# A change to a kernel

A Trainium2 kernel in raw Bass. Each change is traced through the code before it is run; then its result is given, and at the end why.

## The inputs

From the reference program:

~~~python
D_MODEL = 1024
BATCH = 1
SEQ = 512
DEPTH = 2
GRID_W = 64
CTX_LEN = 256
N_MIXERS = 2
N_ATTN_LAYERS = (DEPTH + N_MIXERS - 1) // N_MIXERS
N_RET_LAYERS = DEPTH // N_MIXERS
HEAD_DIM = 64
N_HEADS = D_MODEL // HEAD_DIM
N_KV_HEADS = N_HEADS // 4
GQA_GROUP = N_HEADS // N_KV_HEADS
WINDOW = 128
ATTN_BLOCK = 128
ATTN_PROJ = (N_HEADS + 2 * N_KV_HEADS) * HEAD_DIM
RET_HEADS = D_MODEL // 256
RET_QK_DIM = D_MODEL // RET_HEADS
RET_V_DIM = 2 * D_MODEL // RET_HEADS
RET_VWIDTH = 2 * D_MODEL
RET_CHUNK = 128
RET_PROJ = 2 * D_MODEL + 2 * RET_VWIDTH
D_FF = -(-8 * D_MODEL // (3 * 256)) * 256
ROPE_BASE = 10000.0
EPS = 1e-6
NEG_INF = -1e30
N_GROUPS = 4
GROUP_W = D_MODEL // N_GROUPS
HEADS = 4
HEAD_DIM_2 = GROUP_W // HEADS
CHUNK = 128
DIFF_QK = HEAD_DIM_2 // 2
ROT_HALF = DIFF_QK // 2
ROPE_THETA = 10000.0
Q_BLOCK = 128
D_FF_2 = 2816
G_AU, G_AV, G_BX, G_BB, G_BC, G_CF, G_DQ, G_DK, G_DV = range(9)
IN_COLS = 9 * GROUP_W
KV_COL0 = G_DK * GROUP_W
def setup_inputs(seed=0):
    out = dict(first_inputs(seed))
    for name, value in second_inputs(seed + 1).items():
        if name != "x":
            out[name + "_2"] = value
    return out
def setup_inputs(seed=0):
    import zlib
    import numpy as np
    out = dict(_drawn_inputs(seed))
    spreads = {}
    factors = {'norm1_g': 6.986,
     'norm2_g': 5.839,
     'attn_q_norm': 8.0,
     'attn_k_norm': 8.0,
     'attn_sink': 8.0,
     'ret_gn_g': 8.0,
     'norm1_g_2': 5.331,
     'norm2_g_2': 26.606,
     'gmlp_bs_2': 64.0,
     'lambda_q1_2': 41.89,
     'lambda_k1_2': 5.937,
     'lambda_q2_2': 119.643,
     'lambda_k2_2': 8.0,
     'subln_g_2': 200.0,
     'final_g_2': 23.787,
     'gmlp_ws_2': 2.704}
    for name, (base, spread) in spreads.items():
        noise = np.random.default_rng([zlib.crc32(name.encode()), seed]).standard_normal(out[name].shape)
        drawn = base * np.exp(spread * noise) if base else spread * noise
        out[name] = jnp.asarray(drawn.astype(out[name].dtype))
    for name, factor in factors.items():
        out[name] = (out[name] * factor).astype(out[name].dtype)
    return out
~~~

## The kernel

This version passes the check below. Parts that the changes do not touch are left out, as marked.

~~~python
from contextlib import ExitStack
import concourse.bass as bass
from concourse import mybir
import numpy as np
ALU = mybir.AluOpType
ACT = mybir.ActivationFunctionType
F32 = mybir.dt.float32
F32R = mybir.dt.float32r
BF16 = mybir.dt.bfloat16
AX = mybir.AxisListType.X
P = 128
D = 1024
KT = D // P
S = 512
L = 256
T = S + L
# ... lines 17 to 19 left out
FC = FT // CH
# ... lines 21 to 26 left out
ALL = ((0, S, 0), (S, T, 1))
# ... lines 28 to 41 left out
    def up(self, name, event, by=1):
        h = self.handle(name)
        self.n[name] += by
        self.values[name, event] = self.n[name]
        return h, by
# ... lines 47 to 49 left out
def plan_units():
    units, first = [], {}
    def add(key, tensor, indices, n):
# ... lines 53 to 59 left out
    add(("out", 0), "wo0", range(KT), UNIT)
    ffn(0)
    add("ret", "wret", range(64), UNIT)
    ffn(1)
    for l in (2, 3):
        add(("zin", l), f"zin{l}", range(18), UNIT)
        add(("out", l), f"zout{l}", range(KT), UNIT)
        ffn(l)
    return units, first
class Memory:
    def __init__(self, nc, ctx):
        self.nc, self.top = nc, (nc.sbuf_base + 63) // 64 * 64
# ... lines 72 to 77 stand in the diff
        self.top += 8 * T - 16 * L
        self.WR = [t(f"WR{s}", [P, DUNIT]) for s in range(2)]
        self.WH = [t(f"WH{s}", [P, DUNIT], F32R) for s in range(2)]
        self.WL = [t(f"WL{s}", [P, DUNIT], F32R) for s in range(2)]
# ... lines 82 to 93 left out
        self.PS = [ctx.enter_context(nc.psum_tensor(f"PS{b}", [P, 1024], F32)) for b in range(4)]
# ... lines 95 to 98 left out
        self.top = stage
        self.attention()
        self.top = stage
        self.feed_forward()
        self.top = stage
        self.retention()
        self.top = stage
# ... lines 106 to 113 left out
    def first_ada(self):
        self.AR0 = []
        for i, at in enumerate(FIRST_ADA):
            self.top = at
            self.AR0.append(self.tile(f"AR0{i}", [P, 4, 512]))
        self.top = FIRST_ADA[1] + 4 * 2048
        self.EV0 = self.tile("EV0", [P, 512])
    def feed_forward(self):
        t = self.tile
        self.WK = [t(f"WK{i}", [P, T]) for i in range(3)]
        top = self.top
# ... lines 125 to 128 left out
        self.top = top
# ... lines 130 to 132 left out
    def attention(self):
# ... lines 134 to 137 left out
        top = self.top
# ... lines 139 to 148 left out
        self.top = top
# ... lines 150 to 157 left out
    def retention(self):
# ... lines 159 to 171 left out
        self.rON = t("rON", [P, P])
        self.rGG = t("rGG", [P, 16])
        self.rDS = self.rO[:].rearrange("p a b -> p (a b)")[:, 0:NU]
# ... lines 175 to 182 stand in the diff
        self.SLG = t("SLG", [P, 1])
# ... lines 184 to 209 stand in the diff
    return t[:, a:b, :].rearrange("p a b -> p (a b)")
def segments(l):
    return ALL if l in (0, 2) else IMG
HEADS = 6 * 16
# ... lines 214 to 221 stand in the diff
    return bank(ps, 4 + m // 2)[:, L * (m % 2):L * (m % 2) + L]
def keys(b):
    if b > 3:
        return [0, 1]
    return [1 + b] * (b > 0) + [2 + b, 0, 1] + [3 + b] * (b < 3)
def runs(tiles):
    out = []
    for at, k in enumerate(tiles):
# ... lines 230 to 236 left out
def ada_slots():
    at, v = {}, 0
    for ch in range(CH):
        for j in range(FC):
            at["up", ch, j] = (v, v + 1)
            v += 2
        if ch == 0:
            for m in range(NV - 2 * FT):
                at["down", ch, m] = (v,)
                v += 1
# ... lines 247 to 260 stand in the diff
                for a, b, _ in segs:
# ... lines 262 to 271 stand in the diff
                    for a, b, _ in segs:
                        mm = PE.matmul(dst[v][:, a:b], w[(u + v) % 2][:, k * P:(k + 1) * P], h[:, k, a:b],
                                       start=(k == 0 and i == 0), stop=(k == KT - 1 and i == 2))
                if k == KT - 1:
                    mm.then_inc(*on.up("product", u + v))
    def product_rows(u, nk, k0, width, tiles, dst, first, last, ready=None, paired=False):
        PE.wait_ge(*on("w_lo", u))
        for at in range(nk * len(tiles)):
            k, m = (at // len(tiles), tiles[at % len(tiles)]) if ready else (at % nk, tiles[at // nk])
            if ready and m == tiles[0]:
                PE.wait_ge(*on(ready[0], (*ready[1:], k0 + k)))
            for i, (h, w) in enumerate(((HH, WH), (HH, WL), (HL, WH))):
                mm = PE.matmul(dst(m), h[:, k0 + k, m * P:(m + 1) * P], w[u % 2][:, k * width:(k + 1) * width],
                               start=(first and k == 0 and i == 0 and not (paired and m % 2)),
                               stop=(last and k == nk - 1 and i == 2 and not (paired and m % 2 == 0)))
        mm.then_inc(*on.up("product", u))
# ... lines 288 to 304 left out
    def mean_square(tag, segs):
        for i, t in enumerate((M.WK[2], M.WK[1])):
            PE.wait_ge(*(on("squared", (tag, KT - 1)) if i else on("square_summed", (tag, KT - 2))))
            for a, b, _ in segs:
                mm = PE.matmul(PS[2][:, a:b], M.ONE[:, :], t[:, a:b], start=(i == 0), stop=(i == 1))
        mm.then_inc(*on.up("mean_square", tag))
    def project(l, segs, between=None):
# ... lines 312 to 320 stand in the diff
        for ch in range(CH):
            up, down = FIRST["up", l, ch], FIRST["down", l, ch]
            for j in range(FC):
                jj = ch * FC + j
                if j:
                    free = (gate, (l, jj - 1)), ("up_taken", (l, jj - 1))
                elif ch:
                    free = ("x_down", (l, 0, KT - 2)), ("x_down", (l, 0, KT - 1))
                else:
                    free = None, None
# ... lines 331 to 335 left out
            for m in range(KT):
                after = (None, ("up_taken", (l, (ch + 1) * FC - 1)), (gate, (l, (ch + 1) * FC - 1)))[m] if m < 3 else \
                    ("x_down", (l, ch, m - 2))
                product(down + m, PS[m % 2 if m else 2], (M.DH, M.DL), FC, segs, after, ("d_lo", l, ch) if m == 0 else None)
    def attention():
# ... lines 341 to 362 left out
        for step in range(HEADS + LAG + 2):
# ... lines 364 to 387 left out
            if i >= 0 and i % 2 == 0:
# ... lines 389 to 393 left out
                tiles = keys(b)
# ... lines 395 to 400 left out
    def retention():
        vb = [bank(PS, m) for m in range(6)]
        for h in range(4):
            u = FIRST["ret"] + 16 * h
            after = ("r_out", (h - 1, 3)) if h else None
# ... lines 406 to 450 left out
            for n in range(4):
                half = n % 2
                PE.wait_ge(*on("w_lo", u + 12 + n))
                if n > 1:
                    PE.wait_ge(*on("r_out", (h, n - 2)))
                for v in range(2):
                    for k in range(4):
                        if n == 0 and v == 0:
                            PE.wait_ge(*on("y_lo", (h, k)))
                        for i, (wt, y) in enumerate(((WH, M.rYH), (WH, M.rYL), (WL, M.rYH))):
# ... lines 461 to 464 left out
    def mixers(l):
        segs = segments(l)
        n, nt = segs[-1][1], segs[-1][1] // P
        u = FIRST["zin", l]
        place = lambda m: row_place(PS, m)
# ... lines 470 to 476 stand in the diff
                for t in (1, 0):
                    for h in (2 * t, 2 * t + 1):
                        for m in range(nt):
# ... lines 480 to 517 stand in the diff
            if j < len(heads):
                q, h, nm, m0 = heads[j]
                if j == 0:
                    PE.wait_ge(*on("roped", (l, 3)))
                w, c0 = nm * P, m0 * P
                rows = [slice(64 * (h % 2) + 32 * mp, 64 * (h % 2) + 32 * mp + 32) for mp in range(2)]
                for a in range(0, w, 512):
                    e = min(w, a + 512)
                    for mp, r in enumerate(rows):
                        if j and a == 0:
                            PE.wait_ge(*on("d_max", (l, j - 1, mp)))
                        mm = PE.matmul(PS[mp][:, a:e], M.Z[r, 10 + h // 2, q * P:(q + 1) * P], M.DK[r, h // 2, c0 + a:c0 + e],
# ... lines 530 to 563 stand in the diff
        return square_sums
    PE.wait_ge(*on("c_ready", 0))
    for nb in range(A0):
        ada_sum(0, nb, M.AR0[2 * (nb % 2):2 * (nb % 2) + 2], before_part(0, nb))
        ada_turn(0, nb, M.EV0)
        if nb == A0 - 2:
            mean_square("0a", ALL)
    attention()
    project(0, ALL)
    mean_square("0b", ALL)
# ... lines 574 to 584 left out
def scalar_program(AC, M, on, FIRST, UNITS):
    PS, X, HH, MOD = M.PS, M.X, M.HH, M.MOD
    COPY, SQUARE, IDENT, EXP = ACT.Copy, ACT.Square, ACT.Identity, ACT.Exp
    def refill(u):
        if u >= len(UNITS):
            return
        n = UNITS[u][2]
        AC.wait_ge(*on(f"load{u % 2}", u))
        if u > 1:
            AC.wait_ge(*on("product", u - 2))
        AC.activation(M.WH[u % 2][:, 0:n], M.WR[u % 2][:, 0:n], COPY).then_inc(*on.up("w_hi", u))
    def ada_copy(l, nb, ev):
# ... lines 597 to 599 left out
        AC.activation(ev, M.acc, COPY).then_inc(*on.up("ada_copied", (l, nb)))
    def rsqrt(tag, dst, var, tmp, ready):
        AC.wait_ge(*on(*ready))
        AC.activation(dst, var, ACT.Abs_reciprocal_sqrt, bias=M.EPSC[:, 0:1]).then_inc(*on.up("rsqrt", tag))
        AC.wait_ge(*on("rsqrt", tag))
        AC.activation(tmp, dst, SQUARE, scale=0.5 ** 0.5).then_inc(*on.up("rsqrt_half", tag))
# ... lines 606 to 675 left out
    def attention():
        u = FIRST["qkv"]
        for n in range(10):
# ... lines 679 to 693 left out
            dst = M.aQ[:, n, S:T] if n < 8 else M.aKF[:, 0:L]
# ... lines 695 to 710 left out
        def stack(b, g):
            own = slice(64 * g, 64 * g + 64)
            dst = M.aQS[b % 2][:].rearrange("p (t g) n -> p g t n", g=2)
# ... lines 714 to 720 left out
        for step in range(HEADS + LAG + 4):
# ... lines 722 to 745 left out
    def retention():
        vb = [bank(PS, m) for m in range(6)]
        for h in range(4):
# ... lines 749 to 766 left out
            for m in (0, 2, 4):
                AC.activation(M.rV[:, m, :], vb[m], COPY).then_inc(*on.up("rV", (h, m)))
            for e in range(4):
                d = PS[2 - e // 2][:, 512 * (e % 2):512 * (e % 2) + 512]
                AC.wait_ge(*on("r_values", (h, e)))
                AC.activation(M.rO[:, e, :], d, COPY).then_inc(*on.up("r_copied", (h, e)))
# ... lines 773 to 782 left out
            for e in range(4):
                AC.wait_ge(*on("y", (h, e)))
                AC.activation(M.rYH[:, e, :], M.rO[:, e, :], COPY).then_inc(*on.up("y_hi", (h, e)))
# ... lines 786 to 793 left out
    def mixers(l):
        segs = segments(l)
        n, nt = segs[-1][1], segs[-1][1] // P
        u = FIRST["zin", l]
        Z, T1, T2, GELU = M.Z, M.mT1, M.mT2, ACT.Gelu_apprx_tanh
# ... lines 799 to 801 left out
        for i in range(nt // 2):
            AC.activation(flat(M.AV, 2 * i, 2 * i + 2), bank(PS, 4 + i), GELU).then_inc(*on.up("av_gelu", (l, i)))
        AC.wait_ge(*on("av_gelu", (l, nt // 2 - 1)))
        for q, t in enumerate((T1, T2)):
# ... lines 806 to 861 stand in the diff
                for mp in range(2):
                    p = M.dP[mp][j % (3 - mp)][:, 0:w]
# ... lines 864 to 875 stand in the diff
            AC.activation(N[t][:, 0:n], M.OD[:, t, 0:n], SQUARE).then_inc(*on.up("o_squared", (l, t)))
        for t in range(2):
            rsqrt(("o", l, t), N[2 + t][:, 0:n], PS[2 + t][:, 0:n], N[t][:, 0:n], ("o_square_sum", (l, t)))
            AC.wait_ge(*on("o_scaled", (l, t)))
            AC.activation(HH[:, 6 + t, 0:n], M.OD[:, t, 0:n], COPY).then_inc(*on.up("mix_hi", (l, 6 + t)))
# ... lines 881 to 884 left out
    AC.activation(M.LT[0], M.LT[1], EXP, scale=-1.0).then_inc(*on.up("decay_exp", 0))
# ... lines 886 to 905 left out
    for l in (2, 3):
        n = segments(l)[-1][1]
        mixers(l)
        AC.wait_ge(*on("mix_lo", (l, 7)))
# ... lines 910 to 915 left out
def vector_program(VE, M, on, FIRST, UNITS):
    PS, X, HH, HL, MOD, SCL = M.PS, M.X, M.HH, M.HL, M.MOD, M.SCL
    def refill(u):
        if u >= len(UNITS):
            return
        n = UNITS[u][2]
        VE.wait_ge(*on("w_hi", u))
        VE.tensor_tensor(M.WL[u % 2][:, 0:n], M.WR[u % 2][:, 0:n], M.WH[u % 2][:, 0:n].bitcast(F32),
                         ALU.subtract).then_inc(*on.up("w_lo", u))
    def step(ins, event):
        ins.then_inc(*on.up("step", event))
        VE.wait_ge(*on("step", event))
# ... lines 928 to 935 left out
        for which in range(2):
# ... lines 937 to 960 left out
        VE.scalar_tensor_tensor(dst, tmp, 1.5, dst, ALU.subtract, ALU.mult, reverse0=True).then_inc(*on.up("rms", tag))
        VE.wait_ge(*on("rms", tag))
    def norm(tag, l, which, segs, modulation=None):
# ... lines 964 to 966 left out
        def low(k):
            t = M.TT[k % 5]
            VE.wait_ge(*on("h_hi", (tag, k)))
            if k == 0 and modulation is None:
                for a, b, j in segs:
                    i = VE.scalar_tensor_tensor(HL[:, k, a:b], t[:, a:b], MOD[:, l, 24 * which + k, j:j + 1],
                                                HH[:, k, a:b].bitcast(F32), ALU.add, ALU.subtract)
            else:
                i = VE.tensor_tensor(HL[:, k, 0:n], t[:, 0:n], HH[:, k, 0:n].bitcast(F32), ALU.subtract)
            i.then_inc(*on.up("h_lo", (tag, k)))
# ... lines 977 to 1007 left out
        segs = segments(l)
# ... lines 1009 to 1028 left out
                    ada_tiles(ada, slots["up", ch, j][:1])
# ... lines 1030 to 1039 left out
                    ada_tiles(ada, slots["up", ch, j][1:])
# ... lines 1041 to 1051 left out
    def attention():
        u = FIRST["qkv"]
        VE.wait_ge(*on("table", "attention"))
        T1 = M.aSQ[:, 0:S]
        for n in range(10):
# ... lines 1057 to 1069 left out
            dst = M.aQ[:, n, 0:S] if n < 8 else M.aKF[:, L:T]
            VE.tensor_tensor(dst, T1, M.aT2[:, :], ALU.add).then_inc(*on.up("rope", n))
# ... lines 1072 to 1095 left out
        def stack(b, g):
            own, other = slice(64 * g, 64 * g + 64), slice(64 - 64 * g, 128 - 64 * g)
            dst = M.aQS[b % 2][:].rearrange("p (t g) n -> p g t n", g=2)
# ... lines 1099 to 1103 left out
        for at in range(HEADS + LAG + 5):
# ... lines 1105 to 1132 left out
    def retention():
        vb = [bank(PS, m) for m in range(6)]
        T1, T2, DC, TMP, DS = M.rAT[:, 0, :], M.rAT[:, 1, :], M.rDC[:, :], M.rTMP, M.rDS
        def rope(h, what, pa, pb, dst):
            e = (h, what)
            step(VE.tensor_tensor(T1, pa[:, 0:S], M.rCOS[:, :], ALU.mult), ("r1", e))
            step(VE.tensor_tensor(T2, pb[:, 0:S], M.rSIN[:, :], ALU.mult), ("r2", e))
            step(VE.tensor_tensor(dst[:, 0, 0:S], T1, T2, ALU.subtract), ("r3", e))
            step(VE.tensor_tensor(T1, pa[:, 0:S], M.rSIN[:, :], ALU.mult), ("r4", e))
            step(VE.tensor_tensor(T2, pb[:, 0:S], M.rCOS[:, :], ALU.mult), ("r5", e))
            VE.tensor_tensor(dst[:, 1, 0:S], T1, T2, ALU.add).then_inc(*on.up("r_rope", e))
# ... lines 1144 to 1210 left out
    def mixers(l):
        segs = segments(l)
# ... lines 1213 to 1215 left out
        Z, T1, T2, RT, AV, LAM, LQ = M.Z, M.mT1, M.mT2, M.mRT, M.AV, M.LAM, M.LQ
# ... lines 1217 to 1224 left out
        VE.tensor_scalar(M.MS[0][:, 0:g], M.MS[0][:, 0:g], 1.0 / 64, None, ALU.mult).then_inc(*on.up("av_mean", l))
        newton(("av", l), M.MS[1][:, 0:g], M.MS[0][:, 0:g], M.MS[2][:, 0:g])
        av4 = AV[:, 0:nt, :].rearrange("p m (h d) -> p (m h) d", d=64)
        VE.tensor_tensor(av4, av4, M.MS[1][:, 0:g].unsqueeze(2).to_broadcast([P, g, 64]), ALU.mult).then_inc(*on.up("av_normed", l))
        def lambda_dots():
            VE.wait_ge(*on("table", f"mixers{l}"))
            step(VE.tensor_tensor(LQ[:, 0:2, :], LQ[:, 0:2, :], LQ[:, 2:4, :], ALU.mult), ("lambda", l, 0))
            VE.reduce_sum(LAM[:, 0:2], LQ[:, 0:2, :], AX).then_inc(*on.up("lambda_dots", l))
        def lambda_rest():
            VE.wait_ge(*on("lambda_exp", l))
            step(VE.tensor_tensor(LAM[:, 2:3], LAM[:, 0:1], LAM[:, 1:2], ALU.subtract), ("lambda", l, 1))
            VE.tensor_scalar(LAM[:, 2:3], LAM[:, 2:3], lam0, -1.0, ALU.add, ALU.mult).then_inc(*on.up("step", ("lambda", l, 2)))
            VE.tensor_scalar(M.SLG[:, :], M.SLG[:, :], 1.0 - lam0, None, ALU.mult).then_inc(*on.up("step", ("subln", l)))
        def rope(t):
            q, rt, before = Z[:, 10 + t, 0:S] if t < 2 else M.DK[:, t - 2, 0:S], RT[:, :], {1: 0, 2: 1, 3: 2}.get(t)
            VE.wait_ge(*on("z_copied", (l, 10 + t)))
            if before is not None:
                VE.wait_ge(*on("roped", (l, before)))
            step(VE.stream_shuffle(rt, q, [i ^ 8 for i in range(32)]), ("rope_swapped", l, t))
            VE.tensor_tensor(q, q, M.mCOS[:, :], ALU.mult)
            step(VE.tensor_tensor(rt, rt, M.mSIN[:, :], ALU.mult), ("rope_sin", l, t))
            VE.tensor_tensor(q, q, rt, ALU.add).then_inc(*on.up("roped", (l, t)))
        def gate():
            mixed = [PS[3], PS[2]]
            for t in (1, 0):
                tt = (T1, T2)[t]
                VE.wait_ge(*on("mixed", (l, t)))
                VE.tensor_tensor(tt[:, 0:n].rearrange("p (m q) -> p m q", q=P), mixed[t][:, 0:n].rearrange("p (m q) -> p m q", q=P),
                                 M.BS[:, t:t + 1, :].to_broadcast([P, nt, P]), ALU.add).then_inc(*on.up("mix_biased", (l, t)))
            VE.wait_ge(*on("z_copied", (l, 1)))
            for t in (1, 0):
# ... lines 1256 to 1280 stand in the diff
                gate()
            if p == 6:
                rope(0)
# ... lines 1284 to 1306 stand in the diff
                if j > 2:
                    VE.wait_ge(*on("d_transposed", (l, j - 3)))
                if j > 1:
                    VE.wait_ge(*on("d_prob", (l, j - 2)))
                for mp in range(2):
                    VE.wait_ge(*on("d_scores", (l, j, mp)))
# ... lines 1313 to 1319 stand in the diff
                step(VE.reciprocal(sums, sums), ("d_sum", l, j))
                VE.tensor_tensor(sums[:, 1:2], sums[:, 1:2], LAM[:, 2:3], ALU.mult)
# ... lines 1322 to 1327 stand in the diff
            VE.scalar_tensor_tensor(M.OD[:, t, 0:n], M.OD[:, t, 0:n], M.SLG[:, 0:1], N[2 + t][:, 0:n],
                                    ALU.mult, ALU.mult).then_inc(*on.up("o_scaled", (l, t)))
            low(6 + t, 0, n, M.OD[:, t, 0:n], (l, 6 + t))
    def log_sigmoid():
# ... lines 1332 to 1336 left out
        step(VE.tensor_scalar(s1, z, 2.0, None, ALU.add), "log0")
# ... lines 1338 to 1377 left out
def pool_program(PO, M, on, dram):
    X, WK = M.X, M.WK
# ... lines 1380 to 1422 left out
        segs = segments(l)
# ... lines 1424 to 1429 left out
def sync_program(SP, M, on, FIRST, UNITS, dram, out):
# ... lines 1431 to 1437 left out
    def ada(l, nb, half, buf, after=None):
# ... lines 1439 to 1443 left out
        for t, src in loads:
# ... lines 1445 to 1476 left out
    SP.wait_ge(*on("aV_odd", 5))
    SP.wait_ge(*on("aV", 4))
    SP.wait_ge(*on("q_t1", 9))
    for t, src in ((M.aSK[:, :], dram["sink"]), (M.aMK[:, 0:P], dram["mask"][:, 3 * P:4 * P]),
                   (M.aMK[:, 4 * P:5 * P], dram["mask"][:, 5 * P:6 * P])):
        SP.dma_start(t, src).then_inc(*on.up("mask", 0, 16))
    SP.dma_start(M.aID[:, :], dram["ident"]).then_inc(*on.up("aID", 0, 16))
# ... lines 1484 to 1486 left out
    SP.wait_ge(*on("o_lo", (5, 1)))
    feed_forward(0)
    SP.wait_ge(*on("product", FIRST["down", 0, 1] + KT - 1))
    SP.wait_ge(*on("ada_taken", (1, NV - 1)))
    table("retention", ((M.rCOS[:, :], dram["cos256"]), (M.rSIN[:, :], dram["sin256"]), (M.rGG[:, :], dram["gngain"])))
    u = FIRST["ret"]
    for h in range(4):
        if h:
            SP.wait_ge(*on("r_out", (h - 1, 3)))
        if h == 1:
            SP.wait_ge(*on("h_lo", ("1a", KT - 1)))
            SP.dma_start(M.X[:, :, S:T], dram["xc2"].rearrange("p (k t) -> p k t", k=KT)).then_inc(*on.up("x_load", 1, 16))
        SP.dma_start(M.rDS, dram["dist"]).then_inc(*on.up("r_dist_load", h, 16))
        for n in range(16):
            load(u + 16 * h + n + 2)
    SP.wait_ge(*on("r_out", (3, 3)))
    feed_forward(1)
    for l in (2, 3):
        SP.wait_ge(*on("product", FIRST["down", l - 1, 1] + KT - 1))
        SP.wait_ge(*on("ada_taken", (l, NV - 1)))
        table(f"mixers{l}", ((M.dBD[:, :], dram["bd64"]), (M.SLG[:, :], dram["subln"][l - 2]), (M.LQ[:, :, :], dram["lambda"][l - 2]),
# ... lines 1508 to 1520 stand in the diff
        if l == 2:
            SP.wait_ge(*on("mix_lo", (l, 7)))
        feed_forward(l)
    for k in range(KT):
        SP.wait_ge(*on("final", k))
        SP.dma_start(out[k], M.X[:, k, 0:S]).then_inc(*on.up("stored", k, 16))
    SP.wait_ge(*on("stored", KT - 1))
# ... lines 1528 to 1536 left out
def layout(x):
# ... lines 1538 to 1565 left out
    heads = [h for p in range(2) for j in range(4) for h in ((2 * p) * 4 + j, (2 * p + 1) * 4 + j)]
# ... lines 1567 to 1617 left out
    def dft(n, fn):
# ... lines 1619 to 1632 left out
def program(shapes, nc_of):
    values = {}
    for final in (False, True):
        nc = nc_of()
        dram = {k: nc.dram_tensor(f"in_{k}", s, F32, kind="ExternalInput").ap() for k, s in shapes.items()}
# ... lines 1638 to 1657 left out
~~~

## The check

Each version is built for the chip and then run in the instruction-level simulator with its race detector on. The run must end, and the outputs must be finite and agree with the reference within bounds. A version can fail by a data race, a semaphore race, a deadlock, NaN or inf, wrong values, a read of memory that it has not written, or a refusal by the build. The simulator fills memory that was never written with NaN and refuses most reads of bytes that still belong to an earlier tile.

## Change 1, to the kernel above

~~~diff
--- before.py
+++ after.py
@@ -72,6 +72,7 @@
         t = self.tile
         self.X = t("X", [P, KT, T])
         self.HH = t("HH", [P, KT, T], F32R)
+        self.HI6 = self.top - 8 * T
         self.HL = t("HL", [P, KT, T], F32R)
         self.top -= 8 * T
         self.CC = t("CC", [P, 2, 2, L])
@@ -175,8 +176,11 @@
         self.rTMP = self.rAT[:].rearrange("p a b -> p (a b)")[:, 0:NU]
     def mixers(self):
         t = self.tile
+        Z = self.top
         self.Z = t("Z", [P, 12, T])
         self.DK = t("DK", [P, 2, T])
+        self.OD = t("OD", [P, 2, T])
+        self.top -= 8 * T
         self.AV = t("AV", [P, 6, L])
         self.DV = t("DV", [P, 6, L])
         self.dBD = t("dBD", [P, P])
@@ -184,26 +188,29 @@
         self.LQ = t("LQ", [P, 4, 32])
         self.LAM = t("LAM", [P, 4])
         self.dID = t("dID", [P, P])
-        top = self.top
+        self.Y = t("Y", [P, 4, 2, 2 * P])
+        self.top -= 64 * P
         self.mT1 = t("mT1", [P, T])
         self.mT2 = t("mT2", [P, T])
         self.mRT = t("mRT", [P, S])
+        self.SW = t("SW", [P, 2, 3])
+        self.MS = [t(f"MS{i}", [P, 24]) for i in range(3)]
+        self.CS = t("CS", [P, 2 * P])
+        self.dNM = t("dNM", [P, 4, 2])
+        self.dRL = t("dRL", [P, 4, 2])
+        top = self.top
         self.WS = t("WS", [P, 4, P])
         self.BS = t("BS", [P, 2, P])
         self.mCOS = t("mCOS", [P, S])
         self.mSIN = t("mSIN", [P, S])
-        self.SW = t("SW", [P, 2, 3])
-        self.MS = [t(f"MS{i}", [P, 24]) for i in range(3)]
-        self.CS = t("CS", [P, 2 * P])
-        self.CN = t("CN", [P, 2, 4, S])
-        self.Y = t("Y", [P, 4, 2, 2 * P])
         self.top = top
         self.dP = [[t(f"dP{m}{i}", [P, T]) for i in range(3 - m)] for m in range(2)]
-        self.dPT = [t(f"dPT{i}", [P, 6, P]) for i in range(4)]
+        self.dPT = [t(f"dPT{i}", [P, 6, P]) for i in range(3)]
         self.NIL = t("NIL", [P, T])
-        self.OD = t("OD", [P, 2, T])
-        self.dNM = t("dNM", [P, 4, 2])
-        self.dRL = t("dRL", [P, 4, 2])
+        self.CN = [t("CN0", [P, 2, S])]
+        for i, at in enumerate((Z + 8 * T, Z + 24 * T, self.HI6)):
+            self.top = at
+            self.CN.append(t(f"CN{i + 1}", [P, 2, S]))
 def bank(ps, m):
     return ps[m // 2][:, 512 * (m % 2):512 * (m % 2) + 512]
 def flat(t, a, b):
@@ -214,8 +221,9 @@
 LAG = 3
 MIX = (0, 1, 8, 9, 10, 11, 12, 13, 2, 6, 4, 3, 7, 5)
 ROWS_AT, MIXED_AT = 8, 6
-def mix_units(l):
-    return [(p + 2 * (p >= ROWS_AT), p, z) for p, z in enumerate(MIX)]
+PACE = {2: 3, 3: 2}
+def mix_place(p):
+    return 2 + p + 2 * (p >= ROWS_AT)
 def diff_heads(l):
     return [(q, h, 6 if q < 4 else 2, 0 if q < 4 else 4) for q in range(segments(l)[-1][1] // P) for h in range(4)]
 def row_place(ps, m):
@@ -247,14 +255,12 @@
     return at
 def tensor_program(PE, M, on, FIRST):
     PS, HH, HL, WH, WL = M.PS, M.HH, M.HL, M.WH, M.WL
-    def product(u, dst, src, nk, segs, after=None, ready=None, between=None):
+    def product(u, dst, src, nk, segs, after=None, ready=None):
         PE.wait_ge(*on("w_lo", u))
         if after:
             PE.wait_ge(*on(*after))
         hi, lo = src
         for k in range(nk):
-            if between and k == 3:
-                between()
             if ready:
                 PE.wait_ge(*on(ready[0], (*ready[1:], k)))
             for i, (w, h) in enumerate(((WH, hi), (WH, lo), (WL, hi))):
@@ -262,10 +268,20 @@
                     mm = PE.matmul(dst[:, a:b], w[u % 2][:, k * P:(k + 1) * P], h[:, k, a:b],
                                    start=(k == 0 and i == 0), stop=(k == nk - 1 and i == 2))
         mm.then_inc(*on.up("product", u))
-    def product_pair(u, dst, segs, ready):
+    def product_tiles(u, dst, tiles, segs):
+        for k in tiles:
+            for i, (w, h) in enumerate(((WH, HH), (WH, HL), (WL, HH))):
+                for a, b, _ in segs:
+                    mm = PE.matmul(dst[:, a:b], w[u % 2][:, k * P:(k + 1) * P], h[:, k, a:b],
+                                   start=(k == 0 and i == 0), stop=(k == KT - 1 and i == 2))
+        if k == KT - 1:
+            mm.then_inc(*on.up("product", u))
+    def product_pair(u, dst, segs, ready, between=None):
         for v in range(2):
             PE.wait_ge(*on("w_lo", u + v))
         for k in range(KT):
+            if between and k == 3:
+                between()
             PE.wait_ge(*on(ready[0], (*ready[1:], k)))
             for v in range(2):
                 for i, (w, h) in enumerate(((WH, HH), (WH, HL), (WL, HH))):
@@ -312,9 +328,10 @@
         u = FIRST["out", l]
         if l == 0:
             PE.wait_ge(*on("o_lo", (5, 1)))
-        for n in range(KT):
-            product(u + n, PS[n % 2], (HH, HL), KT, segs, ("x_out", (l, n - 2)) if n > 1 else None,
-                    ("mix_lo", l) if l and n == 0 else None, between if n == 0 else None)
+        if l:
+            product_pair(u, PS, segs, ("mix_lo", l), between)
+        for n in range(2 * (l > 0), KT):
+            product(u + n, PS[n % 2], (HH, HL), KT, segs, ("x_out", (l, n - 2)) if n > 1 else None)
     def feed_forward(l):
         segs = segments(l)
         gate = "gate_taken" if l < 2 else "gate_taken_conv"
@@ -470,7 +487,8 @@
         for v in range(2):
             product_rows(u + v, 4, 4 * v, L, range(nt), place, v == 0, v == 1, ("h_lo", f"{l}a"), True)
         mixed = [PS[3], PS[2]]
-        for at, p, z in mix_units(l):
+        for p in range(ROWS_AT):
+            z = MIX[p]
             if p == MIXED_AT:
                 PE.wait_ge(*on("av_normed", l))
                 PE.wait_ge(*on("table", f"mixers{l}"))
@@ -480,38 +498,54 @@
                             mm = PE.matmul(mixed[t][64 * (h % 2):64 * (h % 2) + 64, m * P:(m + 1) * P],
                                            M.AV[:, m, 64 * h:64 * h + 64], M.WS[:, h, :], start=True, stop=True)
                     mm.then_inc(*on.up("mixed", (l, t)))
-            if p == ROWS_AT:
-                for t in range(2):
-                    PE.wait_ge(*on("mix_biased", (l, t)))
-                for v in range(2):
-                    product_rows(u + 2 + ROWS_AT + v, 4, 4 * v, L, range(6), place, v == 0, v == 1, None, True)
-            product(u + 2 + at, PS[p % 2], (HH, HL), KT, segs if z < 12 else ALL, ("z_copied", (l, MIX[p - 2])) if p > 1 else None)
-        def features(ms, free):
-            for i, m in enumerate(ms):
-                PE.wait_ge(*on(*free[i % 2]))
-                for t in range(2):
-                    mm = PE.matmul(PS[i % 2][:, 512 * t:512 * t + 2 * P], M.Z[:, 8 + t, m * P:(m + 1) * P], M.CS[:, :],
-                                   start=True, stop=True)
-                mm.then_inc(*on.up("dft_features", (l, m)))
-                free[i % 2] = ("dft_copied", (l, m))
-            PE.wait_ge(*on(*free[0]))
-            PE.wait_ge(*on(*free[1]))
+            product(u + mix_place(p), PS[p % 2], (HH, HL), KT, segs if z < 12 else ALL,
+                    ("z_copied", (l, MIX[p - 2])) if p > 1 else None)
+        for t in range(2):
+            PE.wait_ge(*on("mix_biased", (l, t)))
+        for v in range(2):
+            product_rows(u + 2 + ROWS_AT + v, 4, 4 * v, L, range(6), place, v == 0, v == 1, None, True)
+        pace = PACE[l]
+        def convolved(step):
+            i, part = divmod(step, pace)
+            un = u + mix_place(ROWS_AT + i)
+            if part == 0:
+                PE.wait_ge(*on("w_lo", un))
+                PE.wait_ge(*(on("z_copied", (l, MIX[ROWS_AT + i - 1])) if i else on("dv_copied", (l, 2))))
+            product_tiles(un, PS[3], range(KT * part // pace, KT * (part + 1) // pace), segs)
+        def features(m, after):
+            PE.wait_ge(*on(*after))
+            for t in range(2):
+                mm = PE.matmul(bank(PS, 6 + m % 2)[:, 2 * P * t:2 * P * t + 2 * P], M.Z[:, 8 + t, m * P:(m + 1) * P], M.CS[:, :],
+                               start=True, stop=True)
+            mm.then_inc(*on.up("dft_features", (l, m)))
         def tokens(t, a, cn, nm, w):
             for m in range(nm):
                 for q in range(2):
-                    mm = PE.matmul(PS[2 + t][:, a:a + w], M.Y[:, m, t, q * P:(q + 1) * P], cn(q, m),
+                    mm = PE.matmul(bank(PS, 6 + t)[:, 0:w], M.Y[:, m, t, q * P:(q + 1) * P], cn(q, m),
                                    start=(m == 0 and q == 0), stop=(m == nm - 1 and q == 1))
             mm.then_inc(*on.up("dft_tokens", (l, a, t)))
-        features(range(4), [("z_copied", (l, MIX[-2])), ("z_copied", (l, MIX[-1]))])
-        PE.wait_ge(*on("dft", (l, 0)))
-        PE.wait_ge(*on("dv_copied", (l, 2)))
-        for t in range(2):
-            tokens(t, 0, lambda q, m: M.CN[:, q, m, :], 4, S)
-        if n > S:
-            features((4, 5), [("dft_copied", (l, 2)), ("dft_copied", (l, 3))])
-            PE.wait_ge(*on("dft", (l, 1)))
-            for t in range(2):
-                tokens(t, S, lambda q, m: M.CC[:, q, m, :], 2, L)
+        def fourier(step):
+            if step == 0:
+                for m in range(2):
+                    features(m, ("z_copied", (l, MIX[-1])))
+            elif step == 1:
+                for m in (2, 3):
+                    features(m, ("dft_copied", (l, m - 2)))
+            elif step in (2, 3):
+                for m in (2, 3):
+                    PE.wait_ge(*on("dft_copied", (l, m)))
+                PE.wait_ge(*on("dft", (l, 0)))
+                PE.wait_ge(*on("dft", (l, 1)))
+                tokens(step - 2, 0, lambda q, m: M.CN[2 * q + m // 2][:, m % 2, :], 4, S)
+            elif step == 4 and n > S:
+                for m in (4, 5):
+                    features(m, ("mix_lo", (l, m, 0)))
+            elif step == 5 and n > S:
+                for m in (4, 5):
+                    PE.wait_ge(*on("dft_copied", (l, m)))
+                PE.wait_ge(*on("dft", (l, 2)))
+                for t in range(2):
+                    tokens(t, S, lambda q, m: M.CC[:, q, m, :], 2, L)
         heads = diff_heads(l)
         for step in range(len(heads) + 3):
             j = step
@@ -530,34 +564,33 @@
                                        start=True, stop=True, tile_position=(r.start, 0))
                         if e == w:
                             mm.then_inc(*on.up("d_scores", (l, j, mp)))
-            j = step - 2
-            if 0 <= j < len(heads):
-                PE.wait_ge(*on("d_prob", (l, j)))
-                if j:
-                    PE.wait_ge(*on("d_turned", (l, j - 1)))
-                else:
-                    PE.wait_ge(*on("mix_lo", (l, 4)))
-                for m in range(heads[j][2]):
-                    mm = PE.transpose(PS[2][:, m * P:(m + 1) * P], M.dP[0][j % 3][:, m * P:(m + 1) * P], M.dID[:, :])
-                mm.then_inc(*on.up("d_transposed", (l, j)))
             j = step - 4
             if j >= 0 and j % 2 == 0:
                 q, h, nm, m0 = heads[j]
                 PE.wait_ge(*on("d_turned", (l, j + 1)))
-                if j == 0:
-                    PE.wait_ge(*on("mix_lo", (l, 5)))
-                if h == 0 and q > 1:
-                    PE.wait_ge(*on("d_out", (l, q - 2)))
-                out = bank(PS, 6 + q % 2)[:, (h // 2) * P:(h // 2 + 1) * P]
+                out = PS[2][:, T + (h // 2) * P:T + (h // 2 + 1) * P]
                 for m in range(nm):
                     for g in range(2):
                         mm = PE.matmul(out[64 * g:64 * g + 64, :], M.DV[:, m0 + m, 64 * (h + g):64 * (h + g) + 64],
-                                       M.dPT[(j + g) % 4][:, m, :], start=(m == 0), stop=(m == nm - 1))
+                                       M.dPT[(j + g) % 3][:, m, :], start=(m == 0), stop=(m == nm - 1))
                 mm.then_inc(*on.up("d_values", (l, j // 2)))
+            if step < 6 * pace:
+                convolved(step)
+            else:
+                fourier(step - 6 * pace)
+            j = step - 2
+            if 0 <= j < len(heads):
+                PE.wait_ge(*on("d_prob", (l, j)))
+                PE.wait_ge(*(on("d_turned", (l, j - 1)) if j else on("dv_copied", (l, 1))))
+                if j > 3 and j % 4 == 0:
+                    PE.wait_ge(*on("d_out", (l, heads[j - 4][0])))
+                for m in range(heads[j][2]):
+                    mm = PE.transpose(PS[2][:, m * P:(m + 1) * P], M.dP[0][j % 3][:, m * P:(m + 1) * P], M.dID[:, :])
+                mm.then_inc(*on.up("d_transposed", (l, j)))
         def square_sums():
             for t in range(2):
                 PE.wait_ge(*on("o_squared", (l, t)))
-                PE.wait_ge(*on("d_turned", (l, len(heads) - 1)))
+                PE.wait_ge(*(on("mix_lo", (l, 5)) if t else on("d_out", (l, heads[-1][0]))))
                 for a, b, _ in segs:
                     mm = PE.matmul(PS[2 + t][:, a:b], M.dBD[:, :], (M.dP[0][0], M.dP[0][1])[t][:, a:b], start=True, stop=True)
                 mm.then_inc(*on.up("o_square_sum", (l, t)))
@@ -806,56 +839,69 @@
             mm = nt // 2
             AC.activation(t[:, 0:mm * L], flat(M.AV, q * mm, (q + 1) * mm), SQUARE).then_inc(*on.up("av_squared", (l, q)))
         rsqrt(("av", l), M.MS[1][:, 0:4 * nt], M.MS[0][:, 0:4 * nt], M.MS[2][:, 0:4 * nt], ("av_mean", l))
+        def z_copy(p):
+            un, z = u + mix_place(p), MIX[p]
+            refill(un + 2)
+            AC.wait_ge(*on("product", un))
+            dst, w = (Z[:, z, 0:n], n) if z < 12 else (M.DK[:, z - 12, :], T)
+            AC.activation(dst, PS[p % 2 if p < ROWS_AT else 3][:, 0:w], GELU if z < 2 else COPY).then_inc(*on.up("z_copied", (l, z)))
+        for p in range(ROWS_AT):
+            z_copy(p)
+            if p == 5:
+                AC.wait_ge(*on("lambda_dots", l))
+                AC.activation(M.LAM[:, 0:2], M.LAM[:, 0:2], EXP).then_inc(*on.up("lambda_exp", l))
+        for v in range(2):
+            refill(u + 4 + ROWS_AT + v)
+        AC.wait_ge(*on("product", u + 3 + ROWS_AT))
+        for i in range(3):
+            AC.activation(flat(M.DV, 2 * i, 2 * i + 2), bank(PS, 4 + i), COPY).then_inc(*on.up("dv_copied", (l, i)))
         def middle(v):
             AC.wait_ge(*on("conv_product", (l, v)))
             AC.activation(T2[:, 0:n], T1[:, 0:n], COPY, scale=M.SW[:, v, 1:2]).then_inc(*on.up("sconv_mid", (l, v)))
-        for at, p, z in mix_units(l):
-            if p == ROWS_AT:
-                for v in range(2):
-                    refill(u + 4 + ROWS_AT + v)
-                AC.wait_ge(*on("product", u + 3 + ROWS_AT))
-                for i in range(3):
-                    AC.activation(flat(M.DV, 2 * i, 2 * i + 2), bank(PS, 4 + i), COPY).then_inc(*on.up("dv_copied", (l, i)))
-            refill(u + 4 + at)
-            AC.wait_ge(*on("product", u + 2 + at))
-            dst, w = (Z[:, z, 0:n], n) if z < 12 else (M.DK[:, z - 12, :], T)
-            AC.activation(dst, PS[p % 2][:, 0:w], GELU if z < 2 else COPY).then_inc(*on.up("z_copied", (l, z)))
-            if p == 5:
-                AC.wait_ge(*on("lambda_dots", l))
-                AC.activation(M.LAM[:, 0:2], M.LAM[:, 0:2], EXP).then_inc(*on.up("lambda_exp", l))
-            if p == 11:
-                middle(0)
-        def features(ms):
-            for i, m in enumerate(ms):
-                AC.wait_ge(*on("dft_features", (l, m)))
-                AC.activation(M.Y[:, i, :, :], PS[i % 2][:, :].rearrange("p (t d) -> p t d", t=2)[:, :, 0:2 * P],
-                              COPY).then_inc(*on.up("dft_copied", (l, m)))
-        features(range(4))
-        middle(1)
-        for t, zt in ((0, 0), (1, 1), (2, 4), (3, 5)):
-            if t > 1:
-                AC.wait_ge(*on("sconv", (l, t - 2)))
-            else:
-                AC.wait_ge(*on("mix_gated", (l, 0)))
+        def features(m):
+            AC.wait_ge(*on("dft_features", (l, m)))
+            AC.activation(M.Y[:, m % 4, :, :], bank(PS, 6 + m % 2).rearrange("p (t d) -> p t d", t=2),
+                          COPY).then_inc(*on.up("dft_copied", (l, m)))
+        def high(t, zt):
+            AC.wait_ge(*on("product", u + 17))
+            AC.wait_ge(*(on("sconv", (l, t - 2)) if t > 1 else on("mix_gated", (l, 0))))
             AC.activation(HH[:, t, 0:n], Z[:, zt, 0:n], COPY).then_inc(*on.up("mix_hi", (l, t)))
-        for t in range(2):
-            AC.wait_ge(*on("dft_tokens", (l, 0, t)))
-            AC.activation(HH[:, 4 + t, 0:S], PS[2 + t][:, 0:S], COPY).then_inc(*on.up("mix_hi", (l, 4 + t, 0) if n > S else (l, 4 + t)))
-        if n > S:
-            features((4, 5))
-            for t in range(2):
-                AC.wait_ge(*on("dft_tokens", (l, S, t)))
-                AC.activation(HH[:, 4 + t, S:T], PS[2 + t][:, S:T], COPY).then_inc(*on.up("mix_hi", (l, 4 + t)))
-        heads = diff_heads(l)
-        for step in range(len(heads) + 4):
+        def fourier(step):
+            if step in (0, 1):
+                if step == 0:
+                    AC.wait_ge(*on("sconv", (l, 1)))
+                for m in (2 * step, 2 * step + 1):
+                    features(m)
+            elif step in (2, 3):
+                t = step - 2
+                AC.wait_ge(*on("dft_tokens", (l, 0, t)))
+                AC.activation(HH[:, 4 + t, 0:S], bank(PS, 6 + t), COPY).then_inc(
+                    *on.up("mix_hi", (l, 4 + t, 0) if n > S else (l, 4 + t)))
+            elif step == 4 and n > S:
+                for m in (4, 5):
+                    features(m)
+            elif step == 5 and n > S:
+                for t in range(2):
+                    AC.wait_ge(*on("dft_tokens", (l, S, t)))
+                    AC.activation(HH[:, 4 + t, S:T], bank(PS, 6 + t)[:, 0:L], COPY).then_inc(*on.up("mix_hi", (l, 4 + t)))
+            if step < 4:
+                high(step, (0, 1, 4, 5)[step])
+        heads, pace = diff_heads(l), PACE[l]
+        for step in range(len(heads) + 3):
             j = step - 3
             if 0 <= j < len(heads):
                 nm = heads[j][2]
                 AC.wait_ge(*on("d_transposed", (l, j)))
-                if j > 3:
-                    AC.wait_ge(*on("d_values", (l, (j - 4) // 2)))
-                AC.activation(M.dPT[j % 4][:, 0:nm, :], PS[2][:, 0:nm * P].rearrange("p (a b) -> p a b", b=P),
+                if j > 2:
+                    AC.wait_ge(*on("d_values", (l, (j - 3) // 2)))
+                AC.activation(M.dPT[j % 3][:, 0:nm, :], PS[2][:, 0:nm * P].rearrange("p (a b) -> p a b", b=P),
                               COPY).then_inc(*on.up("d_turned", (l, j)))
+            j = step - 4
+            if j >= 0 and j % 4 == 2:
+                q = heads[j][0]
+                AC.wait_ge(*on("d_values", (l, j // 2)))
+                AC.activation(M.OD[:, :, q * P:(q + 1) * P], PS[2][:, T:T + 2 * P].rearrange("p (t q) -> p t q", t=2),
+                              COPY).then_inc(*on.up("d_out", (l, q)))
             j = step
             if j < len(heads):
                 w = heads[j][2] * P
@@ -864,12 +910,12 @@
                     AC.wait_ge(*on("d_max", (l, j, mp)))
                     AC.activation(p, p, EXP, bias=M.dNM[:, j % 4, mp:mp + 1], scale=-1.0,
                                   accum_out=M.dRL[:, j % 4, mp:mp + 1]).then_inc(*on.up("d_exp", (l, j, mp)))
-            j = step - 5
-            if j >= 0 and j % 4 == 2:
-                q = heads[j][0]
-                AC.wait_ge(*on("d_values", (l, j // 2)))
-                AC.activation(M.OD[:, :, q * P:(q + 1) * P], bank(PS, 6 + q % 2)[:, 0:2 * P].rearrange("p (t q) -> p t q", t=2),
-                              COPY).then_inc(*on.up("d_out", (l, q)))
+            if step < 6 * pace and step % pace == pace - 1:
+                z_copy(ROWS_AT + step // pace)
+            if step in (2 * pace, 5 * pace):
+                middle(step // (3 * pace))
+            if step >= 6 * pace:
+                fourier(step - 6 * pace)
         N = [*M.dP[0], M.dP[1][0]]
         AC.wait_ge(*on("d_out", (l, heads[-1][0])))
         for t in range(2):
@@ -1256,25 +1302,24 @@
                 VE.wait_ge(*on("mix_biased", (l, t)))
                 VE.tensor_tensor(Z[:, t, 0:n], (T1, T2)[t][:, 0:n], Z[:, t, 0:n], ALU.mult).then_inc(*on.up("mix_gated", (l, t)))
             VE.wait_ge(*on("mix_gated", (l, 0)))
-        def conv(v):
-            VE.wait_ge(*on("z_copied", (l, 4 + v)))
-            VE.tensor_tensor(T1[:, 0:n], Z[:, 6 + v, 0:n], Z[:, 2 + v, 0:n], ALU.mult).then_inc(*on.up("conv_product", (l, v)))
-            VE.wait_ge(*on("sconv_mid", (l, v)))
-            for a, b, _ in segs:
-                i = VE.scalar_tensor_tensor(T2[:, a + 1:b], T1[:, a:b - 1], M.SW[:, v, 0:1], T2[:, a + 1:b], ALU.mult, ALU.add)
-            step(i, ("sconv", l, v, 0))
-            for a, b, _ in segs:
-                i = VE.scalar_tensor_tensor(T2[:, a:b - 1], T1[:, a + 1:b], M.SW[:, v, 2:3], T2[:, a:b - 1], ALU.mult, ALU.add)
-            step(i, ("sconv", l, v, 1))
-            VE.tensor_tensor(Z[:, 4 + v, 0:n], T2[:, 0:n], Z[:, 4 + v, 0:n], ALU.mult).then_inc(*on.up("sconv", (l, v)))
-            VE.wait_ge(*on("sconv", (l, v)))
-        for at, p, z in mix_units(l):
-            if p == ROWS_AT:
-                refill(u + 4 + ROWS_AT)
-                rope(2)
-                refill(u + 5 + ROWS_AT)
-                rope(3)
-            refill(u + 4 + at)
+        def conv(v, part):
+            if part == 0:
+                VE.wait_ge(*on("z_copied", (l, 6 + v)))
+                VE.tensor_tensor(T1[:, 0:n], Z[:, 6 + v, 0:n], Z[:, 2 + v, 0:n], ALU.mult).then_inc(*on.up("conv_product", (l, v)))
+            if part == 1:
+                VE.wait_ge(*on("sconv_mid", (l, v)))
+                for a, b, _ in segs:
+                    i = VE.scalar_tensor_tensor(T2[:, a + 1:b], T1[:, a:b - 1], M.SW[:, v, 0:1], T2[:, a + 1:b], ALU.mult, ALU.add)
+                step(i, ("sconv", l, v, 0))
+                for a, b, _ in segs:
+                    i = VE.scalar_tensor_tensor(T2[:, a:b - 1], T1[:, a + 1:b], M.SW[:, v, 2:3], T2[:, a:b - 1], ALU.mult, ALU.add)
+                step(i, ("sconv", l, v, 1))
+            if part == 2:
+                VE.wait_ge(*on("z_copied", (l, 4 + v)))
+                VE.tensor_tensor(Z[:, 4 + v, 0:n], T2[:, 0:n], Z[:, 4 + v, 0:n], ALU.mult).then_inc(*on.up("sconv", (l, v)))
+                VE.wait_ge(*on("sconv", (l, v)))
+        for p in range(ROWS_AT):
+            refill(u + mix_place(p) + 2)
             if p == 2:
                 lambda_dots()
             if p == 5:
@@ -1284,23 +1329,28 @@
                 lambda_rest()
             if p == 7:
                 rope(1)
-            if p == 11:
-                conv(0)
-        conv(1)
+                rope(2)
+        refill(u + 4 + ROWS_AT)
+        rope(3)
+        refill(u + 5 + ROWS_AT)
         def low(k, a, b, src, event):
             VE.wait_ge(*on("mix_hi", event))
             VE.tensor_tensor(HL[:, k, a:b], src, HH[:, k, a:b].bitcast(F32), ALU.subtract).then_inc(*on.up("mix_lo", event))
-        for t, zt in ((0, 0), (1, 1), (2, 4), (3, 5)):
-            low(t, 0, n, Z[:, zt, 0:n], (l, t))
-        for t in range(2):
-            low(4 + t, 0, S, PS[2 + t][:, 0:S], (l, 4 + t, 0) if n > S else (l, 4 + t))
-        if n > S:
-            for t in range(2):
-                low(4 + t, S, T, PS[2 + t][:, S:T], (l, 4 + t))
+        def fourier(at):
+            if at in (1, 2, 3, 4):
+                t = at - 1
+                low(t, 0, n, Z[:, (0, 1, 4, 5)[t], 0:n], (l, t))
+            if at in (3, 4):
+                t = at - 3
+                low(4 + t, 0, S, bank(PS, 6 + t), (l, 4 + t, 0) if n > S else (l, 4 + t))
+            if at == 6 and n > S:
+                for t in range(2):
+                    low(4 + t, S, T, bank(PS, 6 + t)[:, 0:L], (l, 4 + t))
+        VE.wait_ge(*on("roped", (l, 3)))
         VE.memset(M.NIL[:, :], 0.0).then_inc(*on.up("step", ("nil", l)))
         VE.wait_ge(*on("step", ("nil", l)))
-        heads = diff_heads(l)
-        for at in range(len(heads) + 1):
+        heads, pace = diff_heads(l), PACE[l]
+        for at in range(6 * pace + 7):
             j = at
             if j < len(heads):
                 w = heads[j][2] * P
@@ -1313,7 +1363,7 @@
                     VE.tensor_tensor_reduce(M.dP[mp][j % (3 - mp)][:, 0:w], PS[mp][:, 0:w], M.NIL[:, 0:w], -(32 ** -0.5), 3e38,
                                             ALU.add, ALU.min, M.dNM[:, j % 4, mp:mp + 1]).then_inc(*on.up("d_max", (l, j, mp)))
             j = at - 1
-            if j >= 0:
+            if 0 <= j < len(heads):
                 w = heads[j][2] * P
                 p0, p1, sums = M.dP[0][j % 3], M.dP[1][j % 2], M.dRL[:, j % 4, :]
                 VE.wait_ge(*on("d_exp", (l, j, 1)))
@@ -1322,6 +1372,14 @@
                 step(VE.tensor_scalar(p0[:, 0:w], p0[:, 0:w], sums[:, 0:1], None, ALU.mult), ("d_first", l, j))
                 VE.scalar_tensor_tensor(p0[:, 0:w], p1[:, 0:w], sums[:, 1:2], p0[:, 0:w], ALU.mult,
                                         ALU.add).then_inc(*on.up("d_prob", (l, j)))
+            if 0 < at <= 6 * pace and at % pace == 0:
+                refill(u + mix_place(ROWS_AT + at // pace - 1) + 2)
+            for v in range(2):
+                if at in (pace * (3 * v + 2), pace * (3 * v + 2) + 1):
+                    conv(v, at - pace * (3 * v + 2))
+                if at == pace * (3 * v + 3):
+                    conv(v, 2)
+            fourier(at - 6 * pace)
         N = [*M.dP[0], M.dP[1][0]]
         for t in range(2):
             newton(("o", l, t), N[2 + t][:, 0:n], PS[2 + t][:, 0:n], N[t][:, 0:n])
@@ -1508,13 +1566,17 @@
                              (M.WS[:, :, :], dram["gmlp_w"][l - 2]), (M.BS[:, :, :], dram["gmlp_b"][l - 2]),
                              (M.mCOS[:, :], dram["cos32"]), (M.mSIN[:, :], dram["sin32"]), (M.CS[:, :], dram["dft64"]),
                              (M.dID[:, :], dram["ident"]), (M.SW[:, :, :], dram["sconv"][l - 2])))
-        SP.dma_start(M.CN[:, :, :, :], dram["dft512"]).then_inc(*on.up("dft", (l, 0), 16))
+        SP.dma_start(M.CN[0][:, :, :], dram["dft512"][:, 0, 0:2, :]).then_inc(*on.up("dft", (l, 0), 16))
         u = FIRST["zin", l]
         for n in range(18):
             load(u + n + 2)
+        SP.wait_ge(*on("conv_product", (l, 1)))
+        for i in (1, 2):
+            SP.dma_start(M.CN[i][:, :, :], dram["dft512"][:, i // 2, 2 * (i % 2):2 * (i % 2) + 2, :]).then_inc(*on.up("dft", (l, 1), 16))
+        SP.wait_ge(*on("product", u + 17))
+        SP.dma_start(M.CN[3][:, :, :], dram["dft512"][:, 1, 2:4, :]).then_inc(*on.up("dft", (l, 1), 16))
         if l == 2:
-            SP.wait_ge(*on("product", u + 17))
-            SP.dma_start(M.CC[:, :, :, :], dram["dft256"].rearrange("p q (m k) -> p q m k", m=2)).then_inc(*on.up("dft", (l, 1), 16))
+            SP.dma_start(M.CC[:, :, :, :], dram["dft256"].rearrange("p q (m k) -> p q m k", m=2)).then_inc(*on.up("dft", (l, 2), 16))
         u = FIRST["out", l]
         for n in range(KT):
             load(u + n + 2)
~~~

### Trace

1. Hunks in order.
   - Memory: `HI6` names the last two rows of HH. `OD` overlays AV and `Y` overlays mT1/mT2/mRT. dP starts over WS/BS/mCOS/mSIN, dPT drops from 4 buffers to 3, and CN splits into four tiles.
   - `PACE` and `mix_place` replace `mix_units`.
   - PE: `product_tiles` is new, `between` moves to `product_pair`, and `project` pairs units 0 and 1 when l > 0.
   - PE mixers: the last six projections go to PS[3] inside the head loop, followed by the Fourier work in banks 6 and 7; the head outputs move to PS[2] columns 768..1023.
   - ACT, VE: the same work is spread over steps.
   - SP: four CN loads, with CC as event `(l, 2)`.

2. Overlays, with T = 768. A Z row is 4T = 3072 bytes, so `Z + 8 * T` is row 2 and `Z + 24 * T` is row 6. Each CN tile is 2·512·4 = 4096 bytes; `CN[1]`, `CN[2]` and `CN[3]` each lie inside a 6144-byte pair of rows. `HI6` is the end of HH minus 6144, that is rows 6 and 7. Y is 8192 bytes, `64 * P` is 8192, and mT1 + mT2 + mRT is 3072 + 3072 + 2048 = 8192. OD and AV are 6144 each. The part after DV goes from about 41280 to about 41344 bytes with 32-byte padding: growth of 64 bytes.

3. Can a CN load overwrite live Z? CN1 and CN2 wait on `("conv_product", (l, 1))`. That instruction reads Z[7] and Z[3]; `conv_product (l, 0)`, which read Z[6] and Z[2], precedes it, and VE waited on its results. CN3 waits on `product` of u+17, the last zin reader of HH. HH rows 6 and 7 are rewritten only after `o_square_sum`, which follows the tokens in PE order; the Trainium skill states that matmuls complete in program order. The data is safe.

4. CN indices: i = 1 loads q 0, m 2..3; i = 2 loads q 1, m 0..1; i = 3 loads q 1, m 2..3. The reader takes `M.CN[2 * q + m // 2][:, m % 2, :]`, which agrees.

5. Is Y written while T1, T2 or mRT is live? ACT's `fourier(0)` waits on `sconv (l, 1)`, after the last T2 read; roped 3 came earlier on VE. OD over AV: the first `d_out` waits on d_values, which PE issues after its `mixed` matmuls. dP over WS and BS: VE has waited on `mixed`, on mix_biased and on roped 3 before d_max 0. CN0 is loaded early into the former end of Y; what lived there in the feed-forward is in omitted lines.

6. Weight units. mix_place gives u+2..u+9, the rows u+10 and u+11, then u+12..u+17. ACT refills u+4..u+11 in its p loop, then u+12 and u+13, then u+14..u+19 in z_copy 8..13. VE refills the same list, the last six at `at` = pace, 2·pace, ..., 6·pace. For convolved i, PE needs w_lo of u+12+i at step pace·i; VE supplies it at pace·(i−1), after ACT's w_hi at step pace·(i−1)−1. The order closes.

7. Tile ranges with pace 3: 0..1, 2..4, 5..7; with pace 2: 0..3, 4..7. `start` falls on k 0 and the increment on k 7. Nothing else touches PS[3] between the parts. The first part waits on dv_copied 2 (bank 6); later ones wait on the previous z_copied.

8. PS[2]: transposes use columns 0..767 and values 768..1023, so bank 5 is shared. Can PE write it while ACT reads? Values at step s wait on `d_turned` s−3, the newest transpose then issued. Transposes wait on `d_turned` j−1, and for j = 4, 8, ... on `d_out` of the preceding q. Each values group completes before the next transposes, so a cleared bit harms no open sum; the two g halves lie in different quadrants. No collision remains.

9. Three dPT buffers: head j waits on d_values `(j - 3) // 2`. j = 3 waits for pair 0 and j = 5 for pair 1 (heads 2 and 3). PE issues pair 1 at step 6, while ACT turns head 5 at step 8. No cycle.

10. conv for l = 2: part 0 at VE 6 needs z 6, copied at ACT step 5; middle(0) is at ACT step 6; part 1 is at VE 7; part 2 at VE 9 needs z 4, copied at step 8. Second pass: 15, 15, 16, and 18 needing z 5 copied at step 17. For l = 3 the last part is at 12, with z 5 copied at step 11. T2 is rewritten by middle(1) only after conv_product 1, which follows sconv 0.

11. Fourier, l = 2, steps 18..23. At 18 features 0 and 1 need z 5, and ACT waits on sconv 1 from VE 18, which needs scores 18, exp 17 and z 5 copied at step 17. At 19 features 2 and 3 need copies 0 and 1. At 20 and 21 come the tokens. At 22 features 4 and 5 need mix_lo `(l, 4, 0)` and `(l, 5, 0)`, from VE 21 and 22; VE 22 needs scores 22, which PE issues first in step 22. At 23 the short tokens run; VE 24 lowers them, the last trip of range(25). For l = 3, PE ends at step 18, and VE's 19 trips reach all of heads 0..15.

12. Tail: `product_pair` writes PS[0] and PS[1] after the last transpose waited on d_prob 23 (15 for l = 3), hence after the last d_max read. square_sums waits on d_out for PS[2] and on mix_lo `(l, 5)` for PS[3]. Removed waits: the old `mix_lo (l, 4)` guard on PS[2] is replaced by dv_copied 1, since tokens left that tensor.

13. Does `dft` allow a wait to be met by the wrong increment? Cumulative values for l = 2 are 16, then 64 after three loads, then 80 for CC. The repeated key keeps its last value, 64. The CC load follows CN3 with no wait, and the Trainium skill warns that two DMAs sharing a semaphore can fill each other's count. The earlier version also waited for 16 on this semaphore while the CC load could be in flight, and its check reported nothing, so such queueing on the SP queue is at least not always flagged. The exposure is real but not certain.

14. Weighing: data, PSUM and wait order all close; the riskiest new access is CN3 over HH rows 6 and 7, closed by `SP.wait_ge(*on("product", u + 17))`. What remains is the shared `dft` semaphore and unseen feed-forward addresses under CN0. The forecast is a pass, with a semaphore race as the leading alternative.

Verdict before the run: it passes the check (chance of passing: 72 in 100).

### Result

The version failed with a semaphore race.

~~~text
SemaphoreRace: PE (I-11667) waits for semaphore $163 dft >= 64, which can be met by SP (I-28028) (incremented it to 32), SP (I-28029) (incremented it to 48), SP (I-28031) (incremented it to 64) and also by SP (I-28029) (incremented it to 48), SP (I-28031) (incremented it to 64), SP (I-28032) (incremented it to 80): on hardware the wait may pass after either.
~~~

## Trying a fix

Step 13 found it: increments to 32, 48 and 64 are CN1, CN2 and CN3, which PE's wait for 64 must count. The increment to 80 is CC, issued with no wait behind CN3, so its increments can replace CN1's. CC needs ordering after the three.

~~~diff
--- before.py
+++ after.py
@@ -1577,4 +1577,5 @@
         SP.dma_start(M.CN[3][:, :, :], dram["dft512"][:, 1, 2:4, :]).then_inc(*on.up("dft", (l, 1), 16))
         if l == 2:
+            SP.wait_ge(*on("dft", (l, 1)))
             SP.dma_start(M.CC[:, :, :, :], dram["dft256"].rearrange("p q (m k) -> p q m k", m=2)).then_inc(*on.up("dft", (l, 2), 16))
         u = FIRST["out", l]
~~~

SP now passes 64 before it issues CC, so CC's increment follows every increment that PE counts. SP waits only for loads already issued, so no cycle arises, and no semaphore or space is added. Layer 3 has no CC. The earlier wait for 16 was not reported, likely because weight loads order CN0. Faults hidden later in the mixers or under CN0 remain the main risk. Chance of passing: 82 in 100.

The patched version passed the check.

The run confirms that ordering CC behind the counted loads removes the race, and the check reports no other fault; the patched version was not run on a chip. It cures the fault: while CC shares `dft` and PE's wait for 64 does not count it, it has to be ordered behind that wait or behind the increments that PE counts. The new wait also holds back the output weight loads that follow it on SP; a semaphore of its own for CC would need no such wait. That weight loads protect the first count of 16 is a guess at left-out lines.

## Why change 1 failed

The Trainium skill's DMA page gives the rule: two DMAs in flight on one semaphore can fill each other's count, so a wait for less than the sum of all that may be in flight can pass early. An increment that a wait does not count is safe once it is ordered after that wait or after the increments that the wait counted. In the earlier kernel CC shared `dft` with one older load, issued before the weight loads.

By that page a chip can be harmed too: `tokens` could multiply by `M.CN[1]` bytes that still hold Z rows 2 and 3. That harm is not run. For l = 3 there is no CC load, and the totals 96 and 144 are completed by CN loads alone.

The trace in hindsight. Step 13 found the pair, then set it aside because the earlier version "also waited for 16 on this semaphore while the CC load could be in flight, and its check reported nothing". It assumed the two cases alike.

In the earlier kernel SP issued the single `dft512` load before the 18 weight loads, and issued CC only after `product` of u+17. That product needs weight load u+17, issued later on SP than the `dft512` load. Likely this is what ordered the older load first: the skill says a semaphore write lands only after earlier writes from that SDMA engine, if both use the same engines. `CN[0]` likely keeps this protection.

`CN[1]` and `CN[2]` are issued after all 18 loads, so `SP.wait_ge(*on("product", u + 17))` says nothing about them. Counting `CN[0]`, `CN[2]`, `CN[3]` and CC, 16 + 3·16 = 64 without `CN[1]`, would have decided it. Step 14's claim that "data, PSUM and wait order all close" is false for the wait order: PE's wait for 64 can pass early. The byte totals of step 2, 41280 and 41344, are counted from the end of `dID`, not of `DV`; the growth of 64 bytes stands.

To carry over. When several DMAs share one semaphore, check for each wait whether a DMA that it does not count can be in flight together with a counted one and make up the count. A quiet check of the older, differently ordered loads does not answer that.
